# A change to a kernel

A Trainium2 kernel in Tile. Each change is traced through the code before it is run; then its result is given, and at the end why.

## The inputs

From the reference program:

~~~python
D_MODEL = 1024
BATCH = 1
SEQ = 2048
DEPTH = 2
N_MIXERS = 2
N_ATTN_LAYERS = (DEPTH + 1) // 2
N_POOL_LAYERS = DEPTH // 2
N_HEADS = 16
QK_NOPE_DIM = 64
QK_ROPE_DIM = 32
V_HEAD_DIM = 64
Q_LORA_RANK = 256
KV_LORA_RANK = 128
ROPE_THETA = 10000.0
Q_BLOCK = 128
POOL_WINDOWS = (2, 4, 8, 16)
N_POOL_GROUPS = 4
POOL_GROUP_DIM = D_MODEL // N_POOL_GROUPS
N_EXPERT_GROUPS = 8
EXPERTS_PER_GROUP = 8
N_EXPERTS = N_EXPERT_GROUPS * EXPERTS_PER_GROUP
TOP_K_IN_GROUP = 2
D_EXPERT = 256
EXPERT_BLOCK = 128
DEEPNORM_ALPHA = (2 * DEPTH) ** 0.25
DEEPNORM_BETA = (8 * DEPTH) ** -0.25
LN_EPS = 1e-5
RMS_EPS = 1e-6
kernel_name = 'mla_pool_hier_moe_deepnorm'
_drawn_inputs = setup_inputs
def setup_inputs(seed: int = 0) -> dict:
    key = jax.random.key(seed)
    ks = jax.random.split(key, 24)
    f32 = jnp.float32
    nrm = lambda k, shape, s: jax.random.normal(k, shape, f32) * s
    LAT = Q_LORA_RANK + KV_LORA_RANK + QK_ROPE_DIM
    return {
        'x': jax.random.normal(ks[0], (BATCH, SEQ, D_MODEL), f32),
        'positions': (jnp.arange(SEQ, dtype=jnp.int32)[None, :]
                      + jax.random.randint(ks[1], (BATCH, 1), 0, 4096, dtype=jnp.int32)),
        'ln_g': 1.0 + nrm(ks[2], (DEPTH, 2, D_MODEL), 0.02),
        'ln_b': nrm(ks[3], (DEPTH, 2, D_MODEL), 0.02),
        'mla_w_in': nrm(ks[4], (N_ATTN_LAYERS, D_MODEL, LAT), D_MODEL ** -0.5),
        'mla_q_norm': 1.0 + nrm(ks[5], (N_ATTN_LAYERS, Q_LORA_RANK), 0.02),
        'mla_w_uq': nrm(ks[6], (N_ATTN_LAYERS, Q_LORA_RANK, N_HEADS * (QK_NOPE_DIM + QK_ROPE_DIM)), Q_LORA_RANK ** -0.5),
        'mla_kv_norm': 1.0 + nrm(ks[7], (N_ATTN_LAYERS, KV_LORA_RANK), 0.02),
        'mla_w_ukv': nrm(ks[8], (N_ATTN_LAYERS, KV_LORA_RANK, N_HEADS * (QK_NOPE_DIM + V_HEAD_DIM)), KV_LORA_RANK ** -0.5),
        'mla_w_o': nrm(ks[9], (N_ATTN_LAYERS, N_HEADS * V_HEAD_DIM, D_MODEL), (N_HEADS * V_HEAD_DIM) ** -0.5 * DEEPNORM_BETA),
        'pool_w': nrm(ks[10], (N_POOL_LAYERS, N_POOL_GROUPS, POOL_GROUP_DIM, POOL_GROUP_DIM), POOL_GROUP_DIM ** -0.5 * DEEPNORM_BETA),
        'pool_b': nrm(ks[11], (N_POOL_LAYERS, D_MODEL), 0.02),
        'pool_scale': 1.0 + nrm(ks[12], (N_POOL_LAYERS, D_MODEL), 0.1),
        'moe_w_grp': nrm(ks[13], (DEPTH, D_MODEL, N_EXPERT_GROUPS), D_MODEL ** -0.5),
        'moe_b_grp': nrm(ks[14], (DEPTH, N_EXPERT_GROUPS), 0.01),
        'moe_w_exp': nrm(ks[15], (DEPTH, D_MODEL, N_EXPERTS), D_MODEL ** -0.5),
        'moe_b_exp': nrm(ks[16], (DEPTH, N_EXPERTS), 0.01),
        'moe_w1': nrm(ks[17], (DEPTH, N_EXPERTS, D_MODEL, D_EXPERT), D_MODEL ** -0.5),
        'moe_w3': nrm(ks[18], (DEPTH, N_EXPERTS, D_MODEL, D_EXPERT), D_MODEL ** -0.5),
        'moe_w2': nrm(ks[19], (DEPTH, N_EXPERTS, D_EXPERT, D_MODEL), D_EXPERT ** -0.5 * DEEPNORM_BETA),
    }
def setup_inputs(seed=0):
    import zlib
    import numpy as np
    out = dict(_drawn_inputs(seed))
    spreads = {}
    factors = {'mla_q_norm': 8.0,
     'mla_kv_norm': 8.0,
     'pool_b': 3.723,
     'moe_b_grp': 7.327,
     'moe_b_exp': 26.989}
    for name, (base, spread) in spreads.items():
        noise = np.random.default_rng([zlib.crc32(name.encode()), seed]).standard_normal(out[name].shape)
        drawn = base * np.exp(spread * noise) if base else spread * noise
        out[name] = __import__('jax').numpy.asarray(drawn.astype(out[name].dtype))
    for name, factor in factors.items():
        out[name] = (out[name] * factor).astype(out[name].dtype)
    return out
~~~

## The kernel

This version passes the check below. Parts that the changes do not touch are left out, as marked.

~~~python
import math
from contextlib import ExitStack
import numpy as np
import concourse.bass as bass
import concourse.tile as tile
from concourse import mybir
F32 = mybir.dt.float32
F32R = mybir.dt.float32r
BF16 = mybir.dt.bfloat16
I32 = mybir.dt.int32
U32 = mybir.dt.uint32
AF = mybir.ActivationFunctionType
ALU = mybir.AluOpType
AX = mybir.AxisListType
PSUM = bass.MemoryType.PSUM
DRAM = bass.MemoryType.DRAM
P = 128
S = 2048
D = 1024
NT = S // P
ND = D // P
# ... lines 22 to 42 left out
F = 256
NF = F // P
# ... lines 45 to 49 left out
QL = 256
# ... lines 51 to 53 left out
TB = 512
# ... lines 55 to 58 left out
LN_EPS = 1e-5
ALPHA = 4 ** 0.25
TWO_PI = 2 * math.pi
PI_LO = 3.1415925
def groups():
# ... lines 64 to 66 left out
    line = [(p, q) for p in range(AT3, AT2) for q in range(3)]
    threes = [line[i:i + NQ] for i in range(0, len(line), NQ)]
    line = [(p, q) for p in range(AT2 + AT4, NE) for q in range(2)]
# ... lines 70 to 77 left out
    work = mid.pop(0)
    for i in range(len(big)):
        for part in (small, big, mid if i % 3 == 1 else []):
            if part:
                work = work + part.pop(0)
# ... lines 83 to 85 left out
GROUPS, WORK = groups()
G = len(GROUPS)
LINE = list(dict.fromkeys(p for g in WORK for p, _ in GROUPS[g]))
ENDS = [max(i for i, g in enumerate(WORK) if any(x == p for x, _ in GROUPS[g])) for p in LINE]
def block_runs():
# ... lines 91 to 98 left out
    for (_, j, q), run in found.items():
        ps, gs = [p for p, _ in run], [g for _, g in run]
# ... lines 101 to 106 left out
def make_consts(tc, pool):
    nc = tc.nc
    c = Consts()
    c.ident = pool.tile([P, P], F32, name="ident")
    nc.gpsimd.memset(c.ident, 1.0)
    nc.gpsimd.affine_select(c.ident, c.ident, pattern=[[-1, P]], compare_op=ALU.is_equal, fill=0.0,
                            base=0, channel_multiplier=1)
# ... lines 114 to 131 left out
    c.half = pool.tile([P, 2], F32, name="half")
# ... lines 133 to 138 left out
def run_slots(starts):
    starts = {k: list(v) for k, v in starts.items()}
    active = []
    slot = min(starts)
    while active or any(k >= slot for k in starts):
        active += starts.pop(slot, [])
        for g in list(active):
            try:
                next(g)
            except StopIteration:
                active.remove(g)
        slot += 1
# ... lines 151 to 161 left out
def rsqrt(nc, pool, v):
    e, n = nc.vector, v.shape[1]
    y = pool.tile([P, n], I32, name="rsq_y", bufs=4)
    e.tensor_scalar(y, v.bitcast(I32), -0.5, 1597463007.0, op0=ALU.mult, op1=ALU.add)
    yf = y.bitcast(F32)
    h = pool.tile([P, n], F32, name="rsq_h", bufs=4)
    e.tensor_scalar(h, v, -0.5, None, op0=ALU.mult)
    t = pool.tile([P, n], F32, name="rsq_t", bufs=4)
    for i in range(3):
        if n == 1:
            e.tensor_scalar(t, yf, yf, h, op0=ALU.mult, op1=ALU.mult)
        else:
            e.tensor_tensor(t, yf, yf, op=ALU.mult)
            e.tensor_tensor(t, t, h, op=ALU.mult)
        e.scalar_tensor_tensor(v if i == 2 else yf, t, 1.5, yf, op0=ALU.add, op1=ALU.mult)
def rope_tables(tc, pool, w, positions, freq, cs):
    nc = tc.nc
    g, v = nc.gpsimd, nc.vector
    cos = pool.tile([P, S], F32, name="cos")
    sin = pool.tile([P, S], F32, name="sin")
    nf = DR // 2
    n = S * nf // P
    def stages():
# ... lines 185 to 215 left out
        for j in range(P // DR):
            rows = slice(j * DR, (j + 1) * DR)
# ... lines 218 to 221 left out
def projections(tc, c, I, QN, QR, K, KR, V, CS, after):
    nc = tc.nc
    with ExitStack() as ctx, ExitStack() as ctxa:
        pa = ctxa.enter_context(tc.tile_pool(name="pj0", bufs=2, reuse_waits="tile"))
        psa = ctxa.enter_context(tc.tile_pool(name="pj_ps0", bufs=2, space=PSUM, reuse_waits="tile"))
        p1 = ctx.enter_context(tc.tile_pool(name="pj1", bufs=1, side="right", reuse_waits="tile"))
        p2 = ctx.enter_context(tc.tile_pool(name="pj2", bufs=2, side="right", reuse_waits="tile"))
        ps = ctx.enter_context(tc.tile_pool(name="pj_ps", bufs=2, side="right", space=PSUM, reuse_waits="tile"))
        xr = {}
        def load_x(t):
            xr[t] = pa.tile([P, ND, 256], F32, name="xr")
            for j in range(2 if t == 0 else 1):
                sl = slice(j * P, (j + 1) * P) if t == 0 else slice(0, 256)
                nc.sync.dma_start(xr[t][:, :, sl], I["xT"][:, t * P:t * P + 256].rearrange("(k p) t -> p k t", p=P)[:, :, sl])
                yield
        def wtiles(pool, shape, nm):
            return [pool.tile(shape, F32R, name=nm + s, bufs=1) for s in "HL"]
        def wsplit(wt, ap, lo_engine=None, width=1024):
            rows = max(1, width // wt[0].shape[2])
            for i in range(0, wt[0].shape[1], rows):
                ks = slice(i, i + rows)
# ... lines 243 to 257 left out
        def latents(t):
            b, tt = divmod(t, TB // P)
            if t % 2 == 0 and t > 0:
                yield from load_x(t)
            yield from wait_stages(4)
# ... lines 263 to 265 left out
            for h in range(2):
                hs = slice(4 * h, 4 * h + 4)
# ... lines 268 to 275 left out
            sq = pa.tile([P, QL], F32, name="sq", bufs=1)
            ss = pa.tile([P, 2], F32, name="ss")
            nc.scalar.activation(sq, pl[:, 0:QL], AF.Square, accum_out=ss[:, 0:1])
            nc.scalar.activation(sq[:, 0:KL], pl[:, QL:QL + KL], AF.Square, accum_out=ss[:, 1:2])
            yield
            rs = pa.tile([P, 2], F32, name="rs")
            for i, n in enumerate((QL, KL)):
                nc.vector.tensor_scalar(rs[:, i:i + 1], ss[:, i:i + 1], 1.0 / n, RMS_EPS, op0=ALU.mult, op1=ALU.add)
            rsqrt(nc, pa, rs)
            yield
            ln = pa.tile([P, LAT], F32, name="ln")
            nc.vector.tensor_scalar(ln[:, QL:QL + KL], pl[:, QL:QL + KL], rs[:, 1:2], None, op0=ALU.mult)
            nc.vector.tensor_copy(ln[:, QL + KL:], pl[:, QL + KL:])
            nc.scalar.activation(ln[:, 0:QL], pl[:, 0:QL], AF.Copy, scale=rs[:, 0:1])
# ... lines 290 to 295 left out
            for i in range(3):
                nc.tensor.transpose(pc[:, i, :], ln[:, i * P:(i + 1) * P], c.ident)
            nc.tensor.transpose(pc[:DR, 3, :], ln[:, QL + KL:], c.ident)
            yield
            sl = slice(tt * P, (tt + 1) * P)
            for i in range(3):
                nc.scalar.activation(cH[:, i, sl], pc[:, i, :], AF.Copy, scale=gq[:, i:i + 1])
            yield
            for i in range(3):
                nc.vector.scalar_tensor_tensor(cL[:, i, sl], pc[:, i, :], gq[:, i:i + 1], cH[:, i, sl].bitcast(F32),
                                               op0=ALU.mult, op1=ALU.subtract)
            nc.vector.tensor_copy(kr[:, sl], pc[:DR, 3, :])
        def proj(b, col, w, ks, c0):
            cH, cL, kr = cc[b]
            pt = ps.tile([P, TB], F32, name="pt", bufs=4)
            n = 0
            cs = slice(col * P, (col + 1) * P)
# ... lines 313 to 331 left out
        def key_rope(b, tb):
            ky = p2.tile([P, TB], F32, name="qy")
            yield from rope(ky[:DR], cc[b][2], DR, tb)
# ... lines 335 to 343 left out
        def query_rope(b, tb, i):
# ... lines 345 to 347 left out
            yield from rope(y, pt, P, tb)
            nc.sync.dma_start(QR[4 * i:4 * i + 4, :, tb].rearrange("h d t -> (h d) t"), y)
        def value(b, tb, tt):
            cH, cL, kr = cc[b]
            v = p2.tile([P, H * DV], F32, name="v")
            sl = slice(tt * P, (tt + 1) * P)
            pvs = []
            for j in range(2):
                pv = ps.tile([P, TB], F32, name="pt", bufs=4)
                pvs.append(pv)
                cs = slice(H * DN + j * TB, H * DN + (j + 1) * TB)
                for n, (a, w) in enumerate(((cH, wkv[0]), (cL, wkv[0]), (cH, wkv[1]))):
                    nc.tensor.matmul(pv, a[:, 2, sl], w[:, 0, cs], start=(n == 0), stop=(n == 2))
# ... lines 361 to 363 left out
            t0 = b * TB + tt * P
            nc.sync.dma_start(V[t0:t0 + P, :], v)
        def jobs(b):
            tb = slice(b * TB, (b + 1) * TB)
# ... lines 368 to 375 left out
        def at(slot, g):
            starts.setdefault(slot, []).append(g)
        at(0, load_x(0))
        at(0, wsplit(win, I["w_in"]))
        for t in range(4):
            at(4 + 4 * t, latents(t))
        at(ROPE_AT, rope_stages)
        at(10, wsplit(wkv, I["w_ukv"], nc.gpsimd))
        at(14, wsplit(wuq, I["w_uq"], nc.gpsimd))
        base = 4 + 4 * 3 + 17
        per = 27
        for b in range(NB):
            for i, j in enumerate(jobs(b)):
                at(base + b * per + i, j)
            if b + 1 < NB:
                for i in range(4):
                    at(base + b * per - 11 + 7 * i, latents(4 * b + 4 + i))
        def behind():
            ctxa.close()
            for i, _ in enumerate(after()):
                if i % 2:
                    yield
        at(base + 3 * per + LATE, behind())
        run_slots(starts)
class Router:
    def __init__(self, tc, c, pool, work, psum, psum1, w_grp, b_grp, w_exp, b_exp, tag):
        nc = tc.nc
        self.tc, self.nc, self.c = tc, nc, c
        self.work, self.psum = work, psum
# ... lines 405 to 412 left out
        self.exp_ = pool.tile([P, NT, 2], F32, name=f"rexp{tag}")
        self.pos = pool.tile([P, NT, 2], F32, name=f"rpos{tag}")
        self.val = pool.tile([P, NT, 2, 2], F32, name=f"rval{tag}")
        for k in range(2):
            nc.gpsimd.tensor_scalar(self.val[:, :, k, 0], c.tok1, 1.0, float(k * S), op0=ALU.mult, op1=ALU.add)
# ... lines 418 to 423 left out
    def tile(self, t, xT):
        nc, c, w = self.nc, self.c, self.work
# ... lines 426 to 443 left out
        nc.scalar.activation(ge, lg[:, 0:NG], AF.Exp, bias=ngm, accum_out=gs)
# ... lines 445 to 449 left out
        nc.vector.tensor_reduce(es, tmp, axis=AX.X, op=ALU.add)
# ... lines 451 to 460 left out
        ps = w.tile([P, 1], F32, name="ps", bufs=4)
        nc.scalar.activation(pe, em[:, 0:2], AF.Exp, bias=nem, accum_out=ps)
        den = w.tile([P, 1], F32, name="den", bufs=4)
        nc.vector.tensor_tensor(den, ps, gs, op=ALU.mult)
# ... lines 465 to 477 left out
        if t in (FIRST_ORDER_AT, ORDER_AT):
            twice = w.tile([P, 2, NE], BF16, name="oh", bufs=4)
            sums = self.ohsum.unsqueeze(1).broadcast_to([P, 2, NE])
            if t == ORDER_AT:
                nc.vector.tensor_tensor(twice, sums, self.mark.unsqueeze(1).broadcast_to([P, 2, NE]), op=ALU.add)
            else:
                nc.vector.tensor_copy(twice, sums)
# ... lines 485 to 487 left out
        for k in range(2):
            nc.vector.scalar_tensor_tensor(rk[:, k], oh[:, k], 1.0, pr, op0=ALU.mult, op1=ALU.mult, accum_out=self.pos[:, t, k:k + 1])
        yield
        for k in range(2):
# ... lines 492 to 496 left out
            nc.tensor.matmul(self.ptab, ov.rearrange("p v e -> p (v e)"), ohp, start=(t == 0 and k == 0),
                             stop=(t == NT - 1 and k == 1))
    def arrange(self, twice, last):
        nc, c, w = self.nc, self.c, self.work
# ... lines 501 to 507 left out
        above = w.tile([P, 2, NE], F32, name="ov", bufs=2)[:, 0]
        nc.vector.tensor_scalar(above, every, mine, None, op0=ALU.is_gt)
        rank = w.tile([P, 1], F32, name="erank", bufs=1)
        nc.vector.tensor_reduce(rank, above, axis=AX.X, op=ALU.add)
        col = rank
        if last:
            col = w.tile([P, 1], F32, name="ecol", bufs=1)
            at = w.tile([P, 1], F32, name="late", bufs=1)
            nc.vector.tensor_scalar(at, rank, NPRE - 0.5, float(AT3 + NPRE), op0=ALU.is_lt, op1=ALU.mult)
            nc.vector.tensor_scalar(col, rank, AT3 + NPRE - 0.5, float(-NPRE), op0=ALU.is_lt, op1=ALU.mult)
            nc.vector.tensor_tensor(col, col, at, op=ALU.add)
            nc.vector.tensor_tensor(col, col, rank, op=ALU.add)
        perm = self.perm if last else w.tile([P, 2, NE], F32, name="ov", bufs=2)
        for v in range(2 if last else 1):
            nc.vector.tensor_scalar(perm[:, v, :], c.iota[:, 0:NE], col, c.half[:, v:v + 1], op0=ALU.is_equal, op1=ALU.mult)
# ... lines 523 to 537 left out
        nc.vector.tensor_scalar(diag, c.ident[0:NE, 0:NE], near[0:NE], None, op0=ALU.mult)
# ... lines 539 to 541 left out
    def finish(self, pool, tag):
        nc, c, w = self.nc, self.c, self.work
        flat = w.tile([P, RANKS], F32, name="ohp", bufs=2)
        nc.vector.tensor_copy(flat, self.ptab)
        pf = self.psum.tile([P, 2, G], F32, name="plog")
# ... lines 547 to 549 left out
        val = w.tile([P, 2, G], F32, name="fval", bufs=1)
        nc.vector.tensor_copy(val, pf)
        self.isrc, self.idst = slot_rows(nc, w, pool, val[:, 0, :], G, tag)
        self.gate = pool.tile([P, G], F32, name=f"gate{tag}")
        nc.vector.tensor_copy(self.gate, val[:, 1, :])
def slot_rows(nc, w, pool, val, n, tag):
    if val.space != bass.MemoryType.SB:
# ... lines 557 to 564 left out
    nc.vector.tensor_scalar(hi, d, S - 0.5, float(-S), op0=ALU.is_gt, op1=ALU.mult)
# ... lines 566 to 570 left out
class Attention:
    def __init__(self, tc, c, QN, QR, K, KR, V, M, R, OT):
        self.tc, self.nc, self.c = tc, tc.nc, c
        self.QN, self.QR, self.K, self.KR, self.V, self.M, self.R, self.OT = QN, QR, K, KR, V, M, R, OT
        self.kt, self.vs, self.qs, self.live = {}, {}, {}, {}
        self.ready, self.loaded = set(), set()
        self.order = [(hp, b) for hp in range(H // 2) for b in range(NB)]
        self.ctx = ExitStack()
        self.maxima_of_all = self.all_maxima()
    def pool(self, name, bufs, **kw):
        return self.ctx.enter_context(self.tc.tile_pool(name=name, bufs=bufs, reuse_waits="tile", **kw))
    def begin(self):
# ... lines 583 to 585 left out
        self.psm = self.pool("at_psm", 2, space=PSUM)
# ... lines 587 to 602 left out
    def new_keys(self, pool, *heads):
        for h in heads:
            self.kt[h] = pool.tile([DQ + 1, 2, S], F32R, name=f"k{h}")
            self.nc.gpsimd.memset(self.kt[h][DQ:DQ + 1, 0].bitcast(F32), 1.0)
    def load_pair(self, hp, b):
        nc = self.nc
        tb = slice(b * TB, (b + 1) * TB)
        self.loaded.add((hp, b))
        if b == 0:
            self.vs[hp] = self.pq.tile([P, NT, P], F32, name="vt")
# ... lines 613 to 622 left out
    def load_queries(self, hp, b):
        nc = self.nc
        tb = slice(b * TB, (b + 1) * TB)
# ... lines 626 to 631 left out
    def maxima(self, hp, b):
# ... lines 633 to 638 left out
        for tt in range(4):
            for j in range(2):
                kh = self.kt[(2 * hp + j) % 4]
                for ch in range(b + 1):
                    n = TB if ch < b else (tt + 1) * P
                    pm = self.psm.tile([P, TB], F32, name="pm", bufs=2)
                    nm = max(n, 2 * P)
                    nc.tensor.matmul(pm[:, :nm], q[0:DQ, j, 0, tt * P:(tt + 1) * P],
                                     kh[0:DQ, 0, ch * TB:ch * TB + nm], start=True, stop=True)
                    if ch == b:
                        nc.vector.tensor_tensor(pm[:, n - P:n], pm[:, n - P:n], self.maskb, op=ALU.add)
                    nc.vector.tensor_reduce(mx[:, j, tt, ch:ch + 1], pm[:, :n], axis=AX.X, op=ALU.max)
                    yield
        mc = self.pq.tile([P, 2, 4], F32, name="mc")
        nc.vector.tensor_reduce(mc, mx, axis=AX.X, op=ALU.max)
# ... lines 654 to 656 left out
        nc.tensor.transpose(pt[:8, :P], mc.rearrange("p j t -> p (j t)"), self.c.ident)
# ... lines 658 to 664 left out
    def all_maxima(self):
        for i, x in enumerate(self.order):
            if 0 < i + 1 < len(self.order) and self.order[i + 1] != (0, NB - 1):
                self.load_queries(*self.order[i + 1])
            yield from self.maxima(*x)
    def finish(self, hp, b, po, acc):
        nc = self.nc
        yield
        pl = self.ps.tile([P, TB], F32, name="sc", bufs=4)
# ... lines 674 to 682 left out
        else:
            nc.scalar.copy(rl, pl)
            nc.scalar.copy(o, po)
            sums, recs = self.R[hp, b, 0], self.R[hp, b, 1]
            nc.sync.dma_start(sums.rearrange("(j t) -> j t", j=2), rl[0:P:DV])
            yield
            r8 = self.p2.tile([P, 8], F32, name="r8")
            nc.sync.dma_start(r8, sums.rearrange("(p t) -> p t", p=P))
# ... lines 691 to 704 left out
    def scores(self, hp, b, k):
# ... lines 706 to 710 left out
        ks = slice(k * P, (k + 1) * P)
        pe = self.p2.tile([P, 2, TB], F32, name="pe", bufs=4) if k else self.p2.tile([P, 2, TB], F32, name="acc", bufs=3)
        for j in range(2):
            kk = self.kt[(2 * hp + j) % 4]
            sc = self.ps.tile([P, TB], F32, name="sc", bufs=4)
# ... lines 716 to 736 left out
    def run(self, wo):
# ... lines 738 to 741 left out
        self.pso = self.pool("at_pso", 2, space=PSUM)
        self.ps = self.pool("at_ps", 2, space=PSUM)
# ... lines 744 to 746 left out
        for i, (hp, b, k) in enumerate(steps):
# ... lines 748 to 754 left out
            while (hp, b) not in self.ready:
# ... lines 756 to 759 left out
            for g in list(active):
                if next(g, g) is g:
                    active.remove(g)
            pending.append((hp, b, k, pe, c0))
            if len(pending) > 2:
                for _ in range(2):
                    g = self.apply(*pending.pop(0))
                    if g:
                        active.append(g)
        while pending:
            g = self.apply(*pending.pop(0))
            if g:
                active.append(g)
# ... lines 773 to 775 left out
        self.ctx.close()
def normalize(nc, w, z, total):
    nm = w.tile([P, 1], F32, name="lnnm", bufs=4)
    if total.shape[1] == 2:
        nc.vector.tensor_scalar(nm, total[:, 0:1], total[:, 1:2], -1.0 / D, op0=ALU.add, op1=ALU.mult)
    else:
        nc.vector.tensor_scalar(nm, total, -1.0 / D, None, op0=ALU.mult)
    yield
    sq = w.tile([P, D], BF16, name="lnsq", bufs=1)
    rs = w.tile([P, 1], F32, name="lnrs", bufs=4)
    nc.scalar.activation(sq, z, AF.Square, bias=nm, accum_out=rs)
    yield
    nc.vector.tensor_scalar(rs, rs, 1.0 / D, LN_EPS, op0=ALU.mult, op1=ALU.add)
    rsqrt(nc, w, rs)
    nb = w.tile([P, 1], F32, name="lnnb", bufs=4)
    nc.vector.tensor_tensor(nb, nm, rs, op=ALU.mult)
    yield
    nc.scalar.activation(z, z, AF.Identity, bias=nb, scale=rs)
class Norm:
    def __init__(self, tc, pool, work, g, b, tag, queue=None, tiles=None):
        nc = tc.nc
        self.nc, self.work = nc, work
        queue = queue or nc.scalar
        self.g, self.b = tiles or (pool.tile([P, D], F32, name=f"ln{x}{tag}") for x in "gb")
        queue.dma_start(self.g, g.partition_broadcast(P))
        queue.dma_start(self.b, b.partition_broadcast(P))
    def __call__(self, dst, z, total, engine=None):
        nc = self.nc
        yield from normalize(nc, self.work, z, total)
        yield
        (engine or nc.gpsimd).tensor_tensor(z, z, self.g, op=ALU.mult)
        yield
        nc.vector.tensor_tensor(dst, z, self.b, op=ALU.add)
def transposed(nc, c, ps, work, x, out):
    xT = work.tile([P, ND, P], F32, name="rxT")
    out.append(xT)
    for half in range(2):
        pt = ps.tile([P, 4, P], F32, name="rpt", bufs=2)
        for j in range(4):
            k = half * 4 + j
            nc.tensor.transpose(pt[:, j, :], x[:, k * P:(k + 1) * P], c.ident)
        yield
        nc.scalar.copy(xT[:, half * 4:half * 4 + 4, :], pt)
class OutWeights:
    def __init__(self, tc, I, pool):
        self.nc, self.w_o = tc.nc, I["w_o"]
        self.parts = [self.pair(pool, k) for k in range(NWO)]
        self.first = pool.tile([P, 2, ND, P], F32R, name="ofirst")
    @staticmethod
    def pair(pool, k):
        return [pool.tile([P, D], F32R, name=f"wo{s}{k}") for s in "HL"]
# ... lines 827 to 832 left out
def output_projection(tc, c, I, wo, OT, X1, rt_pool, prefetch):
    nc = tc.nc
    with ExitStack() as ctx:
        p1 = ctx.enter_context(tc.tile_pool(name="op1", bufs=1, reuse_waits="tile"))
        ps = ctx.enter_context(tc.tile_pool(name="op_ps", bufs=2, space=PSUM, reuse_waits="tile"))
        ps1 = ctx.enter_context(tc.tile_pool(name="op_ps1", bufs=1, space=PSUM, reuse_waits="tile"))
        w = ctx.enter_context(tc.tile_pool(name="op2", bufs=2, reuse_waits="tile"))
        for k in range(NWO, ND):
            wo.parts.append(wo.pair(p1, k))
            wo.fill(k, w.tile([P, D], F32, name="z", bufs=4))
        rt = Router(tc, c, rt_pool, w, ps, ps1, I["w_grp"][0], I["b_grp"][0], I["w_exp"][0], I["b_exp"][0], "0")
        norm = Norm(tc, p1, w, I["ln_g"][0, 0], I["ln_b"][0, 0], "00")
        loads = []
        os = [wo.first, p1.tile([P, 2, ND, P], F32R, name="osecond")]
        def token_tile(t):
            sl = slice(t * P, (t + 1) * P)
            o = os[t % 2]
            if t:
                wo.load(o, OT, t)
            z = w.tile([P, D], F32, name="z", bufs=4)
            loads.append(nc.sync.dma_start(z, I["x"][sl, :]))
            total = w.tile([P, 2], F32, name="total", bufs=4)
            yield
            for half in range(2):
                pz = ps.tile([P, 512], F32, name="pz", bufs=3)
                hs = slice(half * 512, half * 512 + 512)
                n = 0
                for k in range(ND):
                    for a, b in ((0, 0), (1, 0), (0, 1)):
                        nc.tensor.matmul(pz, o[:, a, k, :], wo.parts[k][b][:, hs], start=(n == 0), stop=(n == 3 * ND - 1))
                        n += 1
                yield
                nc.vector.scalar_tensor_tensor(z[:, hs], z[:, hs], ALPHA, pz, op0=ALU.mult, op1=ALU.add,
                                               accum_out=total[:, half:half + 1])
            yield from norm(z, z, total, nc.vector if t == NT - 1 else None)
            nc.scalar.dma_start(X1[sl, :], z)
            yield
            xT = []
            yield from transposed(nc, c, ps1, w, z, xT)
            yield
            yield from rt.tile(t, lambda k: xT[0][:, k, :])
        starts = tile_slots(token_tile, WO_AHEAD)
        starts.setdefault(FETCH_AT, []).append(prefetch(lambda: rt, lambda: loads[-1]))
# ... lines 876 to 892 stand in the diff
    out += [ya, total]
class PoolMixer:
    def __init__(self, tc, c, I, pool):
        self.tc, self.c, self.I = tc, c, I
        self.band = [pool.tile([P, 4, n], F32, name=f"band{i}") for i, n in enumerate((P, P, REACH))]
        self.pw = pool.tile([P, 4, 2, F], F32, name="pw")
        self.ag = pool.tile([P, D], F32, name="ag")
        self.gcol = pool.tile([P, ND], F32, name="gcol")
        self.cpair = pool.tile([P, D], F32R, name="cpair")
        self.csel = pool.tile([P, P], F32R, name="csel")
    def build(self, row, square):
        nc, c, I = self.tc.nc, self.c, self.I
        pw, ag, gcol, cpair = self.pw, self.ag, self.gcol, self.cpair
        nc.scalar.dma_start(pw, I["pool_w"].rearrange("g (k p) d -> p g k d", p=P))
        nc.scalar.dma_start(gcol, I["ln_g"][0, 1].rearrange("(k p) -> p k", p=P))
        nc.scalar.dma_start(ag, I["ln_g"][0, 1].partition_broadcast(P))
        for g, win in enumerate((2, 4, 8, 16)):
            yield
            first, same, before = (b[:, g, :] for b in self.band)
            nc.gpsimd.affine_select(same, c.ones, pattern=[[1, P]], compare_op=ALU.is_ge, fill=0.0,
                                    base=0, channel_multiplier=-1)
# ... lines 914 to 919 left out
            nc.vector.tensor_tensor(first, first, c.ident, op=ALU.subtract)
            nc.vector.scalar_tensor_tensor(same, same, 1.0 / win, c.ident, op0=ALU.mult, op1=ALU.subtract)
# ... lines 922 to 930 left out
        nc.vector.tensor_scalar(ag, ag, ALPHA, None, op0=ALU.mult)
# ... lines 932 to 939 left out
        nc.vector.scalar_tensor_tensor(const, lb, ALPHA, const, op0=ALU.mult, op1=ALU.add)
# ... lines 941 to 943 left out
        nc.vector.tensor_tensor(one[:, 0:1], c.ident[:, 0:1], c.ident[:, HP:HP + 1], op=ALU.add)
        nc.vector.tensor_copy(self.csel, one[:, 0:1].broadcast_to([P, P]))
def pool_layer(tc, c, I, mixer, X1, Y, X3, rt_pool, prefetch):
    nc = tc.nc
    with ExitStack() as ctx:
        p1 = ctx.enter_context(tc.tile_pool(name="pl1", bufs=1, reuse_waits="tile"))
        ps = ctx.enter_context(tc.tile_pool(name="pl_ps", bufs=2, space=PSUM, reuse_waits="tile"))
        ps1 = ctx.enter_context(tc.tile_pool(name="pl_ps1", bufs=1, space=PSUM, reuse_waits="tile"))
        w = ctx.enter_context(tc.tile_pool(name="pl2", bufs=2, reuse_waits="tile"))
        band, pw, ag, cpair, csel = mixer.band, mixer.pw, mixer.ag, mixer.cpair, mixer.csel
        x2s, loads = {}, []
        n2 = rt = None
        def token_tile(t):
            sl = slice(t * P, (t + 1) * P)
            z = []
            yield from residual(nc, w, X1, Y, sl, z, loads)
            x2, total = z
            x2s[t] = x2
            yield from normalize(nc, w, x2, total)
            yield
            r = w.tile([P, D], F32, name="pres", bufs=4)
            nc.gpsimd.tensor_tensor(r, x2, ag, op=ALU.mult)
            pp = w.tile([P, ND, P], F32, name="pooled")
            for half in range(2):
                pt = ps1.tile([P, 4, P], F32, name="rpt", bufs=2)
                for j in range(4):
                    k = half * 4 + j
                    ks = slice(k * P, (k + 1) * P)
                    nc.tensor.matmul(pt[:, j, :], x2[:, ks], band[0 if t == 0 else 1][:, k // 2, :],
                                     start=True, stop=t == 0)
                    if t > 0:
                        nc.tensor.matmul(pt[:, j, 0:REACH], x2s[t - 1][:, ks], band[2][:, k // 2, :], start=False, stop=True)
                yield
                nc.scalar.copy(pp[:, half * 4:half * 4 + 4, :], pt)
            total = w.tile([P, 2], F32, name="ptotal", bufs=4)
            yield
            for half in range(2):
                hs = slice(half * 512, half * 512 + 512)
                pz = ps.tile([P, 2, F], F32, name="pz")
                nc.tensor.matmul(pz, csel, cpair[:, hs], start=True, stop=False)
                for i in range(2):
                    g = 2 * half + i
                    for k in range(2):
                        nc.tensor.matmul(pz[:, i, :], pp[:, 2 * g + k, :], pw[:, g, k, :], start=False, stop=(i == 1 and k == 1))
                yield
                nc.vector.scalar_tensor_tensor(r[:, hs], pz.rearrange("p a b -> p (a b)"), 1.0, r[:, hs],
                                               op0=ALU.mult, op1=ALU.add, accum_out=total[:, half:half + 1])
            yield from n2(r, r, total, nc.vector if t == NT - 1 else None)
            nc.scalar.dma_start(X3[sl, :], r)
            yield
            xT = []
            yield from transposed(nc, c, ps1, w, r, xT)
            yield
            yield from rt.tile(t, lambda k: xT[0][:, k, :])
        def setup():
            nonlocal n2, rt
            with tc.issue_after(loads[-1].ins):
                n2 = Norm(tc, p1, w, I["ln_g"][1, 0], I["ln_b"][1, 0], "10")
            rt = Router(tc, c, rt_pool, w, ps, ps1, I["w_grp"][1], I["b_grp"][1], I["w_exp"][1], I["b_exp"][1], "1")
            yield
        starts = tile_slots(token_tile, MIX_AHEAD)
        starts[3].append(setup())
        starts.setdefault(FETCH_AT, []).append(prefetch(lambda: rt, lambda: loads[-1]))
        run_slots(starts)
        rt.finish(rt_pool, "1")
    return rt
class Moe:
    def __init__(self, tc, c, X, Y, w1, w3, w2, wpool, tag):
        self.tc, self.nc, self.c = tc, tc.nc, c
        self.X, self.Y = X, Y
        self.w1, self.w3, self.w2 = w1, w3, w2
# ... lines 1015 to 1019 left out
    def load_up(self, e, pool):
        nc = self.nc
        w13 = pool.tile([P, 2, ND, F], F32, name="w13")
        for i, w in enumerate((self.w1, self.w3)):
            self.loaded = nc.sync.dma_start(w13[:, i].rearrange("p k f -> p (k f)"), w[e].rearrange("(p k) f -> p (k f)", p=P))
        return w13
    def load_down(self, e, pool):
        w2 = pool.tile([P, NF, D], F32, name="w2")
        self.loaded = self.nc.sync.dma_start(w2.rearrange("p k d -> p (k d)"), self.w2[e].rearrange("(p k) d -> p (k d)", p=P))
        return w2
    def spare(self, name):
        t = self.wpool.tile([P, 2, ND, F] if name == "w13" else [P, NF, D], F32, name=name)
        t = t.rearrange("p a b c -> p (a b c)" if name == "w13" else "p a b -> p (a b)")
        return [t[:, i:i + D] for i in range(0, t.shape[1], D)]
    def gather(self, xg, idx):
        self.last["Pool"] = self.nc.gpsimd.indirect_dma_start(
            out=xg, out_offset=None, in_=self.X, in_offset=bass.IndirectOffsetOnAxis(ap=idx, axis=0),
            bounds_check=S - 1, oob_is_err=False)
        return xg
    def scatter(self, y, idx):
        st = self.nc.gpsimd.indirect_dma_start(
            out=self.Y, out_offset=bass.IndirectOffsetOnAxis(ap=idx, axis=0), in_=y, in_offset=None,
            bounds_check=2 * S - 1, oob_is_err=False)
        for s in self.scat:
            self.tc.declare_no_dep(st.ins, s.ins, reason="every row of the result is written once")
        self.scat.append(st)
    def load_line(self, i):
        while len(self.up_w) < NE or len(self.down_w) < NE:
            nu, nd = len(self.up_w), len(self.down_w)
            room = {x: n < NE and (n < b or ENDS[n - b] < done) for x, n, b, done in
                    (("up", nu, self.nup, i), ("down", nd, self.ndown, i - 1))}
# ... lines 1051 to 1055 left out
            if kind == "up":
                self.up_w[p] = self.load_up(e, self.wpool if nu % self.nup < NW else self.extra)
            else:
                self.down_w[p] = self.load_down(e, self.wpool if nd % self.ndown < NW else self.extra)
    def turn(self, xg):
# ... lines 1061 to 1063 left out
        for half in range(2):
            pt = self.psum.tile([P, 4, P], F32, name="pt", bufs=2)
            for j in range(4):
                nc.tensor.transpose(pt[:, j, :], x[:, half * 4 + j, :], self.c.ident)
            (nc.vector.tensor_copy if half else nc.scalar.copy)(xT[:, half * 4:half * 4 + 4], pt)
        return xT
    def up(self, xT, ws, gate):
# ... lines 1071 to 1073 left out
        for k in range(ND):
            for j, w in enumerate(ws):
                js = slice(j * n, (j + 1) * n)
# ... lines 1077 to 1082 left out
    def turn_h(self, h):
# ... lines 1084 to 1086 left out
        for k in range(NF):
            nc.tensor.transpose(pt[:, k, :], x[:, k, :], self.c.ident)
# ... lines 1089 to 1091 left out
    def down(self, hT, ws):
        nc = self.nc
        y = self.pool.tile([P, D], F32, name="y", bufs=3)
        n = P // len(ws)
        for half in range(2):
            hs = slice(half * 512, half * 512 + 512)
            py = self.psum.tile([P, 512], F32, name="py", bufs=2)
            for k in range(NF):
                for j, w in enumerate(ws):
                    js = slice(j * n, (j + 1) * n)
                    nc.tensor.matmul(py[js], hT[:, k, js], w[:, k, hs], start=(k == 0), stop=(k == NF - 1), tile_position=(0, j * n))
            (nc.vector.tensor_copy if half else nc.scalar.copy)(y[:, hs], py)
        return y
    def prefetch(self, rt, last):
        while rt() is None or not rt().known:
            yield
        first = (NE - NPRE) // 2
        for i in range(NW):
            with self.tc.issue_after(last().ins):
                e = self.number(rt().first[0:1, first + i:first + i + 1])
                self.up_w[LINE[i]] = self.load_up(e, self.wpool)
                self.down_w[LINE[i]] = self.load_down(e, self.wpool)
            yield from wait_stages(3)
    def main(self, rt, pool, psum, extra, nup, ndown, at, aside):
        self.r, self.pool, self.psum = rt, pool, psum
        self.extra, self.nup, self.ndown = extra, nup, ndown
        nc, r = self.nc, rt
        self.xg = [pool.tile([P, D], F32, name=f"xg{i}", bufs=1) for i in range(3)]
        for t in self.xg:
            nc.gpsimd.memset(t, 0.0)
        def gather(i):
            if i < G:
# ... lines 1124 to 1128 left out
        for i in range(G + 1):
            if i < G:
# ... lines 1131 to 1140 left out
            if i + 1 < G:
                xT = self.turn(self.xg[(i + 1) % 3])
            if i < G:
                hT = self.turn_h(h)
            if i >= at:
                aside = aside() if i == at else aside
                with ExitStack() as behind:
                    for x in self.last.values():
                        behind.enter_context(self.tc.issue_after(x.ins))
                    next(aside, None)
    def counts(self):
# ... lines 1152 to 1170 left out
        thr = col("thr", S // P)
        nc.vector.tensor_scalar(thr, c.iota[:NE, 0:S // P], float(P), lim, op0=ALU.mult, op1=ALU.add)
        cmp = col("cmp", S // P)
        nc.vector.tensor_scalar(cmp, thr, cnt[:, 0:1], None, op0=ALU.is_lt)
        ov = col("ov1")
        nc.vector.tensor_reduce(ov, cmp, axis=AX.X, op=ALU.add)
# ... lines 1177 to 1181 left out
        member, after = col("member", NE), col("after", NE)
        nc.vector.tensor_scalar(member, c.iota[:NE, 0:NE], cum[:, 0:1], None, op0=ALU.is_ge)
        nc.vector.tensor_scalar(after, c.iota[:NE, 0:NE], cum[:, 1:2], None, op0=ALU.is_ge)
        nc.vector.tensor_tensor(member, member, after, op=ALU.subtract)
# ... lines 1186 to 1203 left out
        self.total = pool.tile([1, 1], I32, name="total", bufs=1)
        nc.vector.tensor_copy(self.total, pb[0:1, 0, 3 * NE:3 * NE + 1])
        self.jt = pool.tile([P, 1], F32, name="jt", bufs=1)
        nc.vector.memset(self.jt, 0.0)
    def table(self, expert, first, tag):
        nc, c, r, pool = self.nc, self.c, self.r, self.pool
        sel = pool.tile([P, NT * 2], F32, name="sel", bufs=1)
        nc.vector.tensor_scalar(sel, r.exp_.rearrange("p t k -> p (t k)"), expert, None, op0=ALU.is_equal)
        vs = pool.tile([P, NT * 2, 2], F32, name="vs", bufs=1)
        nc.vector.tensor_tensor(vs, r.val.rearrange("p t k v -> p (t k) v"),
                                sel.unsqueeze(2).broadcast_to([P, NT * 2, 2]), op=ALU.mult)
        pr = pool.tile([P, NT * 2], F32, name="prl", bufs=1)
        nc.vector.tensor_scalar(pr, r.pos.rearrange("p t k -> p (t k)"), first, None, op0=ALU.subtract)
        pt = self.psum.tile([P, NF, P], F32, name="pt2", bufs=1)
        for i in range(NT * 2):
            oh = pool.tile([P, P], F32, name="ohv", bufs=2)
            nc.vector.tensor_scalar(oh, c.iota[:, 0:P], pr[:, i:i + 1], None, op0=ALU.is_equal)
            nc.tensor.matmul(pt[:, 0, 0:2], oh, vs[:, i, :], start=(i == 0), stop=(i == NT * 2 - 1))
        g = pool.tile([P, 1], F32, name=f"govf{tag}", bufs=1)
        nc.vector.tensor_copy(g, pt[:, 0, 1:2])
        return (g, *slot_rows(nc, pool, pool, pt[:, 0, 0:1], 1, f"ovf{tag}"))
    def overflow(self):
        nc, tc, c, pool = self.nc, self.tc, self.c, self.pool
        why = "4096 choices leave fewer than 64 blocks without a slot, 69 tokens or more to each"
        n = nc.values_load(self.total, min_val=0, max_val=NE, skip_runtime_bounds_check_because=why)
        with tc.For_i(0, n):
            self.scat = []
            joh = pool.tile([P, NE], F32, name="joh", bufs=1)
            nc.vector.tensor_scalar(joh, c.iota[:, 0:NE], self.jt, None, op0=ALU.is_equal)
            jm = pool.tile([P, 2, NE], F32, name="jm", bufs=1)
            nc.vector.tensor_tensor(jm, self.bl, joh.unsqueeze(1).broadcast_to([P, 2, NE]), op=ALU.mult)
            eb = pool.tile([P, 2], F32, name="eb", bufs=1)
            nc.vector.tensor_reduce(eb, jm, axis=AX.X, op=ALU.add)
            nc.vector.tensor_scalar(self.jt, self.jt, 1.0, None, op0=ALU.add)
            ei = pool.tile([1, 1], I32, name="eit", bufs=1)
            nc.vector.tensor_copy(ei, eb[0:1, 0:1])
            e = self.number(ei)
            w13, w2 = self.load_up(e, self.wpool), self.load_down(e, self.wpool)
# ... lines 1242 to 1247 stand in the diff
        dp = ctx.enter_context(tc.tile_pool(name="dram", bufs=1, space=DRAM))
        cp = ctx.enter_context(tc.tile_pool(name="consts", bufs=1, reuse_waits="tile"))
        X1 = dp.tile([S, D], F32, name="X1")
        X3 = dp.tile([S, D], F32, name="X3")
        Y = [dp.tile([2 * S, D], F32, name=f"Y{i}") for i in range(2)]
        QN = dp.tile([H, DN, S], F32, name="QN")
        QR = dp.tile([H, DR, S], F32, name="QR")
        K = dp.tile([H, DN, S], F32, name="K")
        KR = dp.tile([DR, S], F32, name="KR")
        CS = dp.tile([4, DR // 2, S], F32, name="CS")
        V = dp.tile([S, H * DV], F32, name="V")
        M = dp.tile([H // 2, NB, 8, P], F32, name="M")
        R = dp.tile([H // 2, NB, 2, 2 * TB], F32, name="R")
        OT = dp.tile([2, H * DV, S], F32, name="OT")
        c = make_consts(tc, cp)
        rp = ctx.enter_context(tc.tile_pool(name="rt", bufs=1, reuse_waits="tile"))
        attn = Attention(tc, c, QN, QR, K, KR, V, M, R, OT)
        projections(tc, c, I, QN, QR, K, KR, V, CS, attn.begin)
        wos = ctx.enter_context(ExitStack())
        wo = OutWeights(tc, I, wos.enter_context(tc.tile_pool(name="wo", bufs=1, side="right", reuse_waits="tile")))
        attn.run(wo)
        wp = ctx.enter_context(tc.tile_pool(name="wp", bufs=3, reuse_waits="tile"))
        moe = [Moe(tc, c, X, Y[i], I["w1"][i], I["w3"][i], I["w2"][i], wp, str(i)) for i, X in enumerate((X1, X3))]
        def experts(i, rt, nup, ndown, at, aside):
            with tc.tile_pool(name="mp", bufs=2, reuse_waits="tile") as mp, tc.tile_pool(name="mps", bufs=2, space=PSUM, reuse_waits="tile") as mps:
                with ExitStack() as ex:
                    xu = ex.enter_context(tc.tile_pool(name="wx", bufs=nup - NW, side="right", reuse_waits="tile"))
                    stages = lambda: aside(lambda: mp.tile([P, D], F32, name="y", bufs=3), lambda: mp.tile([P, P], F32, name="ohv", bufs=2))
                    moe[i].main(rt, mp, mps, xu, nup, ndown, at, stages)
                moe[i].overflow()
        rt = output_projection(tc, c, I, wo, OT, X1, rp, moe[0].prefetch)
        wos.close()
        with ExitStack() as mix:
            pool = mix.enter_context(tc.tile_pool(name="mix", bufs=1, side="right", reuse_waits="tile"))
            mixer = PoolMixer(tc, c, I, pool)
            experts(0, rt, 5, 5, MIX_AT, mixer.build)
            rt = pool_layer(tc, c, I, mixer, X1, Y[0], X3, rp, moe[1].prefetch)
        norms, xs = [], []
        def ending(row, square):
# ... lines 1287 to 1309 stand in the diff
    a = {k: np.asarray(v) for k, v in inputs.items()}
    w_in = a["mla_w_in"][0]
    w_uq = a["mla_w_uq"][0].reshape(QL, H, DQ)
    w_ukv = a["mla_w_ukv"][0].reshape(KL, H, DN + DV)
    rot = w_uq[:, :, DN:]
    freq = np.power(np.float32(10000.0), -np.arange(0, DR, 2, dtype=np.float32) / np.float32(DR))
    arrays = {
        "xT": a["x"][0].T,
        "x": a["x"][0],
        "positions": np.tile(a["positions"][0].reshape(-1, S * DR // 2 // P), (DR // 2, 1)),
        "invf": np.repeat(freq, P // (DR // 2))[:, None],
        "w_in": w_in,
        "w_uq": np.concatenate([w_uq[:, :, :DN].reshape(QL, -1), rot.reshape(QL, -1)], axis=1),
        "w_ukv": np.concatenate([w_ukv[:, :, :DN].reshape(KL, -1), w_ukv[:, :, DN:].reshape(KL, -1)], axis=1),
        "q_norm": a["mla_q_norm"][0],
        "kv_norm": a["mla_kv_norm"][0],
        "w_o": a["mla_w_o"][0],
        "ln_g": a["ln_g"],
        "ln_b": a["ln_b"],
        "pool_w": a["pool_w"][0],
        "pool_b": a["pool_b"][0],
        "pool_scale": a["pool_scale"][0],
# ... lines 1332 to 1337 left out
        "w2": a["moe_w2"],
# ... lines 1339 to 1341 left out
    I = {k[3:-5]: nc.dram_tensor(k, v.shape, mybir.dt.from_np(v.dtype), kind="ExternalInput").ap()
         for k, v in arrays.items()}
    out = nc.dram_tensor("out_0_dram", (S, D), F32, kind="ExternalOutput").ap()
# ... lines 1345 to 1347 left out
    return r.results[0]["out_0_dram"].reshape(1, S, D)
~~~

## The check

Each version is built for the chip and then run in the instruction-level simulator with its race detector on. The run must end, and the outputs must be finite and agree with the reference within bounds. A version can fail by a data race, a semaphore race, a deadlock, NaN or inf, wrong values, a read of memory that it has not written, or a refusal by the build. The simulator fills memory that was never written with NaN and refuses most reads of bytes that still belong to an earlier tile. Tile gives a tile its slot at its first write; tiles of one tag take their slots in the order in which the code first writes them, while other ready work may be reordered; a deadlock over slots is found when the kernel is built.

## Change 1, to the kernel above

~~~diff
--- before.py
+++ after.py
@@ -876,17 +876,16 @@
         run_slots(starts)
         rt.finish(rt_pool, "0")
     return rt
-def residual(nc, w, X, Y, sl, out, loads, x=None, bufs=6, engine=None):
+def residual(nc, w, X, Y, sl, out, loads):
     t0 = sl.start
-    ya = w.tile([P, D], F32, name="rya", bufs=bufs)
+    ya = w.tile([P, D], F32, name="rya", bufs=6)
     nc.sync.dma_start(ya, Y[sl, :])
     yb = w.tile([P, D], F32, name="ryb")
     loads.append(nc.sync.dma_start(yb, Y[t0 + S:t0 + S + P, :]))
-    if x is None:
-        x = w.tile([P, D], F32, name="rx")
-        nc.sync.dma_start(x, X[sl, :])
+    x = w.tile([P, D], F32, name="rx")
+    nc.sync.dma_start(x, X[sl, :])
     yield
-    (engine or nc.gpsimd).tensor_tensor(ya, ya, yb, op=ALU.add)
+    nc.gpsimd.tensor_tensor(ya, ya, yb, op=ALU.add)
     yield
     total = w.tile([P, 1], F32, name="rtotal", bufs=4)
     nc.vector.scalar_tensor_tensor(ya, x, ALPHA, ya, op0=ALU.mult, op1=ALU.add, accum_out=total)
@@ -1242,6 +1241,45 @@
             g, isrc, idst = self.table(eb[:, 0:1], eb[:, 1:2], "")
             hT = self.turn_h(self.up(self.turn(self.gather(self.xg[0], isrc)), [w13], g))
             self.scatter(self.down(hT, [w2]), idst)
+def last_norm(tc, c, Y, xs, norm, out):
+    nc = tc.nc
+    with tc.tile_pool(name="fin", bufs=3, reuse_waits="tile") as w, tc.tile_pool(name="fin_ps", bufs=4, space=PSUM, reuse_waits="tile") as ps:
+        def pair(n):
+            t0 = 2 * n * P
+            y = []
+            for k in range(2):
+                y.append(w.tile([P, 2, D], F32, name=f"fy{k}"))
+                nc.sync.dma_start(y[k], Y[k * S + t0:k * S + t0 + 2 * P, :].rearrange("(i p) d -> p i d", p=P))
+            yield
+            sums = []
+            for i in range(2):
+                pz = ps.tile([P, 2, 512], F32, name="fz")
+                sums.append(pz)
+                for half in range(2):
+                    for k in range(2):
+                        nc.tensor.matmul(pz[:, half], c.ident, y[k][:, i, half * 512:half * 512 + 512], start=(k == 0), stop=(k == 1))
+            yield
+            z = y[0]
+            total = w.tile([P, 2], F32, name="ftotal")
+            for i in range(2):
+                nc.vector.scalar_tensor_tensor(z[:, i], xs[2 * n + i], ALPHA, sums[i].rearrange("p a b -> p (a b)"),
+                                               op0=ALU.mult, op1=ALU.add, accum_out=total[:, i:i + 1])
+            nm = w.tile([P, 2], F32, name="fnm")
+            nc.vector.tensor_scalar(nm, total, -1.0 / D, None, op0=ALU.mult)
+            yield
+            o = w.tile([P, 2, D], F32, name="fo")
+            rs = w.tile([P, 2], F32, name="frs")
+            for i in range(2):
+                sq = w.tile([P, D], BF16, name="fsq", bufs=1)
+                nc.scalar.activation(sq, z[:, i], AF.Square, bias=nm[:, i:i + 1], accum_out=rs[:, i:i + 1])
+                nc.vector.scalar_tensor_tensor(o[:, i], z[:, i], nm[:, i:i + 1], norm.g, op0=ALU.add, op1=ALU.mult)
+            yield
+            nc.vector.tensor_scalar(rs, rs, 1.0 / D, LN_EPS, op0=ALU.mult, op1=ALU.add)
+            rsqrt(nc, w, rs)
+            for i in range(2):
+                nc.vector.scalar_tensor_tensor(o[:, i], o[:, i], rs[:, i:i + 1], norm.b, op0=ALU.mult, op1=ALU.add)
+                nc.scalar.dma_start(out[t0 + i * P:t0 + (i + 1) * P, :], o[:, i])
+        run_slots({n: [pair(n)] for n in range(NT // 2)})
 def program(tc, I, out):
     nc = tc.nc
     with ExitStack() as ctx:
@@ -1287,23 +1325,13 @@
             with tc.issue_after(moe[1].loaded.ins):
                 gb = moe[1].spare("w2")
                 norms.append(Norm(tc, None, None, I["ln_g"][1, 1], I["ln_b"][1, 1], "11", nc.sync, gb))
-                for name in ("w13", "w13", "w2"):
+                for name in ("w13", "w13", "w2", "w13", "w2"):
                     for x in moe[1].spare(name):
                         nc.sync.dma_start(x, X3[len(xs) * P:(len(xs) + 1) * P, :])
                         xs.append(x)
             yield
         experts(1, rt, 6, 6, G, ending)
-        with tc.tile_pool(name="fin2", bufs=6, reuse_waits="tile") as w:
-            norm = norms[0]
-            norm.work = w
-            def token_tile(t):
-                sl = slice(t * P, (t + 1) * P)
-                z = []
-                yield from residual(nc, w, X3, Y[1], sl, z, [], xs[t] if t < len(xs) else None, 8, nc.vector if t % 2 else None)
-                o = w.tile([P, D], F32, name="fo")
-                yield from norm(o, *z)
-                nc.scalar.dma_start(out[sl, :], o)
-            run_slots({t: [token_tile(t)] for t in range(NT)})
+        last_norm(tc, c, Y[1], xs, norms[0], out)
 def kernel(**inputs):
     import concourse.bacc as bacc
     from concourse.bass_utils import run_bass_kernel_spmd
~~~

### Trace

1. The diff, hunk by hunk.
 - `residual`: drops `x`, `bufs`, `engine`; tag `rya` keeps 6 buffers, `rx` is always loaded, the add always runs on gpsimd.
 - `last_norm` is new: SBUF pool `fin` (3 buffers; tags fy0, fy1, ftotal, fnm, fo, frs, fsq, and the rsqrt tags), PSUM pool `fin_ps` (4 buffers, tag fz of [P,2,512] fp32). It holds matmuls against `c.ident`, vector and scalar work, and output DMAs.
 - `ending`: the spare list grows from w13,w13,w2 to w13,w13,w2,w13,w2.
 - The old `fin2` loop is replaced by `last_norm(tc, c, Y[1], xs, norms[0], out)`.

2. `residual` callers. `pool_layer` calls `residual(nc, w, X1, Y, sl, z, loads)` with seven arguments and the defaults: bufs 6, x None, gpsimd. The new body does exactly that. The only caller with extra arguments was the removed loop. Closed.

3. Number of entries in `xs`. `spare("w13")` is [P,2,ND,F]: 2*8*256 = 4096 columns, 4 slices of D. `spare("w2")` is [P,2,1024]: 2 slices. The old list gave 4+4+2 = 10; the new one gives 4+4+2+4+2 = 16 = NT. `xs[2n+i]` reaches index 15 at n=7. The X3 rows read are `len(xs)*P` up to 15*128..2048. Closed by the count.

4. Slots of `wp`. Are there enough buffers for the spares? `wp` has bufs=3 for each tag. The spares are w2 (gb), w13, w13, w2, w13, w2: three w2 and three w13. Each live tile has a distinct slot, since the count per tag equals 3. Previously two w2 and two w13 were taken, leaving one of each tag for `overflow`, which runs after `main`: `self.load_up(e, self.wpool), self.load_down(e, self.wpool)`. The order of writes decides this.

5. Order of `ending` against overflow. `experts(1, rt, 6, 6, G, ending)` passes at=G; in `main` the loop `for i in range(G + 1)` reaches i=G, runs `aside = aside() if i == at else aside`, then `next(aside, None)`. The whole spare block precedes the single `yield`, so all six spares are first written by DMAs in `main`. Then `moe[i].overflow()` runs and traces one w13 and one w2 from the same pool inside `tc.For_i(0, n)`. The loop body is traced even if n is zero at run time, so each of its tiles needs a slot.

6. Does an overflow tile find a slot? Tag w13 in `wp`: slots 0, 1, 2 go to the three spares. They are read in `last_norm`, `nc.vector.scalar_tensor_tensor(z[:, i], xs[2 * n + i], ...)`, traced after `overflow`. The w13 of `overflow` is the fourth tile after those in write order. Its slot frees only once a spare's last reader has run. The earliest spare holds xs[0..3], read in pair(0) and pair(1); the next hold xs[4..7], and xs[10..13] after the w2's xs[8..9]. Those readers come behind the loop in program order.

7. Can the readers precede the loop? pair(0) reads `Y[k * S + t0...]` of Y[1], to which the loop's `self.scatter` writes. The add consumes `sums[i]`, a matmul product of `y[k]`, loaded from Y. So the reader of xs[0] needs the Y load, which needs the loop's scatter, which needs w13 and w2 of the loop, which need a slot held by a spare until that reader. That is a cycle. The same holds for w2: gb holds `norm.g` and `norm.b`, read in every pair, and xs[8..9] and xs[14..15] hold the other two.

8. Could the pool grant a slot otherwise? Is `wpool` for moe[1] the same `wp`? Yes, `Moe(tc, c, X, Y[i], ..., wp, str(i))`, bufs=3, and `self.extra` is closed by the end of `with ExitStack() as ex` before `overflow`; in any case `overflow` names `self.wpool`. Does the overflow reuse a slot of older expert weights? The tag's three slots each pass to a spare first, because tiles of one tag are first written in the code's order and the loop's write comes fourth. The old version left it two w13 spares and two w2 spares, so its third slot came from finished expert weights; that matches NW slots per tag and explains the shorter list. The lines that define NW are left out, but `bufs=3` is printed.

9. Does a spare with no reader release early? No: all of xs[0..15] are read by pairs 0..7, and gb by each pair. The release of a tile depends on all its accessors, so none can be dropped before the loop.

10. Space for `fin`. fy0, fy1, fo are 8 KiB each at 3 buffers = 72 KiB per partition, fsq 2 KiB, and the rest small. The old `fin2` held rya 8*4 + ryb 6*4 + rx 6*4 + fo 6*4 = 104 KiB, plus lnsq 2 KiB. The new one is smaller. PSUM: fz is 2*512*4 = 4 KiB, 2 banks, times 4 = 8 banks = 16 KiB, the whole PSUM; `mps` is closed with `experts`, and the mixing pools are closed too. Fits.

11. Matmul legality. `pz[:, half]` is 512 fp32, exactly one bank, with start at k=0 and stop at k=1; each half sits in its own bank, so no first matmul clears the other half's written bits, the zero region being one 2 KiB bank according to the Trainium skill's PSUM page. fp32 ident against fp32 y. Vector reads one PSUM operand (sums, two banks) and one SBUF operand. `accum_out` goes into `total[:, i:i+1]`. Fine.

12. Numerics. `nm` is minus the mean; sq accumulates (z-mean)^2; `o = (z+nm)*g`, then `*rs + b`. `rsqrt(nc, w, rs)` with n=2 takes the tensor_tensor branch, which the latents also use. `z = y[0]` is overwritten after the matmuls read it, a WAR that Tile tracks. Every tile is written before it is read. Closed.

13. Weighing. The arithmetic, banks and space close. The slot cycle of steps 5 to 7 holds on every schedule: the loop in `overflow` needs a fourth w13 and a fourth w2 while all three of each are held by tiles whose readers depend on that loop's scatter into Y[1]. The forecast is a deadlock over slots, found while the kernel is built.

Verdict before the run: it deadlocks (chance of passing: 5 in 100).

### Result

The version deadlocked.

~~~text
DeadlockException: Deadlock detected!
Tile w13_26002 (needed by I-25978, BassTileLoopBlock from kernel.py::1228) is waiting for a slot of tag 'w13' (without tag= or offset=, a tile's tag is its name) of pool 'wp' (bufs=3); all of that tag's slots are held by w13_25949, w13_25954, w13_25962.
If the tiles on a line above must be live at the same time, raise bufs= for their tag or give some of them another tag.
  line 1373, in kernel: with tile.TileContext(nc) as tc:
~~~

## Trying a fix

Step 7's cycle is the fault: `w13_26002`, needed by the loop `I-25978`, is the fourth `w13` of `wp`, and the three named holders are the spares. A repair can leave `overflow` one slot of each tag; its slots can serve the last spares after the loop.

~~~diff
--- before.py
+++ after.py
@@ -1326,5 +1326,5 @@
                 gb = moe[1].spare("w2")
                 norms.append(Norm(tc, None, None, I["ln_g"][1, 1], I["ln_b"][1, 1], "11", nc.sync, gb))
-                for name in ("w13", "w13", "w2", "w13", "w2"):
+                for name in ("w13", "w13", "w2"):
                     for x in moe[1].spare(name):
                         nc.sync.dma_start(x, X3[len(xs) * P:(len(xs) + 1) * P, :])
@@ -1332,4 +1332,8 @@
             yield
         experts(1, rt, 6, 6, G, ending)
+        for name in ("w13", "w2"):
+            for x in moe[1].spare(name):
+                nc.sync.dma_start(x, X3[len(xs) * P:(len(xs) + 1) * P, :])
+                xs.append(x)
         last_norm(tc, c, Y[1], xs, norms[0], out)
 def kernel(**inputs):
~~~

Before the loop the spares hold two `w13` and two `w2`, as in the passing kernel, so `overflow` gets the third of each. The last spares wait only for the loop's tiles, and `xs` still reaches 10 + 4 + 2 = 16. The pools keep their sizes. The remaining risk is a fault in `last_norm` that the run never reached, such as its two-bank vector read. That read was checked in the trace, so a pass is likely. Chance of passing: 88 in 100.

The patched version passed the check.

The run confirms that freeing one slot of each tag ends the deadlock and that `last_norm` gives right values; the patched version was not run on a chip. The patch cures the fault. It gives up the early load of `xs[10]` to `xs[15]`: those six tiles, of 128 rows each, now wait for the loop's tiles. The try calls `w13_26002` the fourth `w13` of `wp`; it is the fourth counted from the first spare, since `prefetch` and `load_line` had already taken `w13` tiles from that pool for the experts. The w2 half was not tested alone, so the run does not prove that it was needed.

## Why change 1 failed

The deciding rule is that a tag has `bufs` slots and a tile keeps its own until its last use has ended; it comes from the message and the code. Before the change, `("w13", "w13", "w2")` with `gb` took two slots of each tag, and the third of each was left to the body of `tc.For_i` in `overflow`.

On a chip. The build stops while the instructions are being ordered, so no program exists and nothing reaches a chip.

The trace in hindsight. Steps 5 to 7 decided it and hold. The message confirms the w13 half; the w2 half of step 7 was not run alone, since the build stops at w13. Step 8's "The old version left it two w13 spares and two w2 spares" is worded wrongly: the old version took two of each and left the loop one, as step 4 says. Its remark that the count "matches NW slots per tag" rests on a left-out value of `NW`, though the verdict needs only the printed `bufs=3`. The patched version keeps `last_norm`, so its run bears out steps 11 and 12 for the check.

To carry over. When a change parks more long-lived tiles in a shared pool, count them per tag against `bufs`, including any later tile of that tag, in a loop body or elsewhere, that is taken before the last use of the parked tiles. Then check whether that last use depends on the work that needs the later tile.
